# A change to a kernel

A Trainium2 kernel in Tile. Each change is traced through the code before it is run; then its result is given, and at the end why.

## The inputs

From the reference program:

~~~python
D_MODEL = 2048
BATCH = 1
SEQ = 512
DEPTH = 1
CHUNK = 64
Q_BLOCK = 128
MIX_WIDTH = D_MODEL
DIFF_HEADS = 4
DIFF_QK_DIM = 128
DIFF_V_DIM = 2 * DIFF_QK_DIM
DIFF_WIDTH = DIFF_HEADS * DIFF_V_DIM
GMLP_CHUNK = 128
GMLP_GROUPS = 8
GMLP_GROUP_DIM = 128
GMLP_WIDTH = GMLP_GROUPS * GMLP_GROUP_DIM
IN_DIM = 3 * DIFF_HEADS * 2 * DIFF_QK_DIM // 2 * 2 // 2 * 1 + 0
IN_DIM = 2 * (DIFF_HEADS * 2 * DIFF_QK_DIM) + DIFF_WIDTH + 2 * GMLP_WIDTH
NUM_BUCKETS = 32
MAX_DISTANCE = 128
FFN_HIDDEN = ((8 * D_MODEL // 3 + 255) // 256) * 256
PLE_DIM = 256
EPS = 1e-6
NEG_INF = -1e30
kernel_name = "hybrid_diffattn_gmlp_chunk_causal_block"
_drawn_inputs = setup_inputs
def setup_inputs(seed: int = 0) -> dict:
    key = jax.random.key(seed)
    ks = jax.random.split(key, 24)
    f32 = jnp.float32
    nrm = lambda k, shape, s: jax.random.normal(k, shape, f32) * s
    gain = lambda k, shape: 1.0 + 0.05 * jax.random.normal(k, shape, f32)
    return {
        "x": jax.random.normal(ks[0], (BATCH, SEQ, D_MODEL), f32),
        "p": jax.random.normal(ks[1], (DEPTH, BATCH, SEQ, PLE_DIM), f32),
        "w_in": nrm(ks[2], (DEPTH, D_MODEL, IN_DIM), D_MODEL ** -0.5),
        "w_out": nrm(ks[3], (DEPTH, MIX_WIDTH, D_MODEL), MIX_WIDTH ** -0.5),
        "attn_norm_g": gain(ks[4], (DEPTH, D_MODEL)),
        "ffn_norm_g": gain(ks[5], (DEPTH, D_MODEL)),
        "final_norm_g": gain(ks[6], (D_MODEL,)),
        "lambda_q1": nrm(ks[7], (DEPTH, DIFF_QK_DIM), 0.1),
        "lambda_k1": nrm(ks[8], (DEPTH, DIFF_QK_DIM), 0.1),
        "lambda_q2": nrm(ks[9], (DEPTH, DIFF_QK_DIM), 0.1),
        "lambda_k2": nrm(ks[10], (DEPTH, DIFF_QK_DIM), 0.1),
        "subln_g": gain(ks[11], (DEPTH, DIFF_V_DIM)),
        "rel_bias": nrm(ks[12], (NUM_BUCKETS, DIFF_HEADS), 0.2),
        "gmlp_ln_g": gain(ks[13], (DEPTH, GMLP_WIDTH)),
        "gmlp_ln_b": nrm(ks[14], (DEPTH, GMLP_WIDTH), 0.02),
        "gmlp_ws": nrm(ks[15], (DEPTH, GMLP_GROUPS, GMLP_CHUNK, GMLP_CHUNK), GMLP_CHUNK ** -0.5),
        "gmlp_b": gain(ks[16], (DEPTH, GMLP_GROUPS, GMLP_CHUNK)),
        "ffn_w1": nrm(ks[17], (DEPTH, D_MODEL, FFN_HIDDEN), D_MODEL ** -0.5),
        "ffn_w3": nrm(ks[18], (DEPTH, D_MODEL, FFN_HIDDEN), D_MODEL ** -0.5),
        "ffn_w2": nrm(ks[19], (DEPTH, FFN_HIDDEN, D_MODEL), FFN_HIDDEN ** -0.5),
        "pl_w_up": nrm(ks[20], (DEPTH, PLE_DIM, D_MODEL), PLE_DIM ** -0.5),
        "pl_w_gate": nrm(ks[21], (DEPTH, D_MODEL, D_MODEL), D_MODEL ** -0.5),
    }
def setup_inputs(seed=0):
    import zlib
    import numpy as np
    out = dict(_drawn_inputs(seed))
    spreads = {}
    factors = {'lambda_k1': 3.912,
     'lambda_q2': 3.816,
     'gmlp_ln_g': 3.485,
     'gmlp_ln_b': 8.0,
     'gmlp_b': 3.154,
     'ffn_norm_g': 3.08,
     'subln_g': 4.478}
    for name, (base, spread) in spreads.items():
        noise = np.random.default_rng([zlib.crc32(name.encode()), seed]).standard_normal(out[name].shape)
        drawn = base * np.exp(spread * noise) if base else spread * noise
        out[name] = __import__('jax').numpy.asarray(drawn.astype(out[name].dtype))
    for name, factor in factors.items():
        out[name] = (out[name] * factor).astype(out[name].dtype)
    return out
~~~

## The kernel

This version passes the check below. Parts that the changes do not touch are left out, as marked.

~~~python
import math
from contextlib import ExitStack, nullcontext
import numpy as np
import concourse.bass as bass
import concourse.tile as tile
from concourse import mybir
from concourse.masks import make_identity
from concourse._compat import with_exitstack
F32 = mybir.dt.float32
F32R = mybir.dt.float32r
AF = mybir.ActivationFunctionType
ALU = mybir.AluOpType
AX = mybir.AxisListType
PSUM = bass.MemoryType.PSUM
DRAM = bass.MemoryType.DRAM
P = 128
D = 2048
T = 512
KT = D // P
# ... lines 20 to 23 left out
HID = 5632
HT = HID // P
EPS = 1e-6
NEG = -1e30
CK = 4
SKEW = 2
AHEAD = 4
# ... lines 31 to 36 stand in the diff
TAB = 3 * P
BIAS_W = 5 * P
EDGES = (8, 12, 16, 23, 32, 46, 64, 91)
def bucket(rel):
# ... lines 41 to 51 stand in the diff
    nc = tc.nc
    const = ctx.enter_context(tc.tile_pool(name="const", bufs=1))
    sm = ctx.enter_context(tc.tile_pool(name="sm", bufs=4))
    dr = ctx.enter_context(tc.tile_pool(name="dr", bufs=1, space=DRAM))
    pt = ctx.enter_context(tc.tile_pool(name="pt", bufs=2, space=PSUM))
    ctx.enter_context(tc.tile_pool(name="pad", side="right", bufs=1)).tile([P, 24], F32, name="pad")
    ident = const.tile([P, P], F32, name="ident")
    make_identity(nc, ident)
# ... lines 60 to 63 left out
    gain = const.tile([P, 2, KT], F32, name="gain")
# ... lines 65 to 67 left out
    side, bias = [], []
# ... lines 69 to 76 left out
    def drain_side():
        while side:
            tick()
    recent, loaded, product = [], [], []
    def behind():
        stack = ExitStack()
        for i in recent + product:
            stack.enter_context(tc.issue_after(i.ins))
        return stack
    def following(fn, *a):
        with behind():
            fn(*a)
    def split(dst, src, scale=None):
        hi, lo = dst
        if scale is None:
            recent[:] = (nc.scalar.copy(out=hi, in_=src),
                         nc.vector.tensor_tensor(out=lo, in0=src, in1=hi.bitcast(F32),
                                                 op=ALU.subtract))
        else:
            nc.scalar.activation(hi, src, AF.Copy, scale=scale)
            nc.vector.scalar_tensor_tensor(out=lo, in0=src, scalar=scale, in1=hi.bitcast(F32),
                                           op0=ALU.mult, op1=ALU.subtract)
    def pool(name, side=None, **kw):
        return tc.tile_pool(name=name, side=side, reuse_waits="tile", **kw)
    wraw = 3
    def load_w(src, n):
        raw = rp.tile([P, CK, 256], F32, name="raw", bufs=wraw)
        hi = wp.tile([P, CK, 256], F32R, name="whi", bufs=2)
        lo = wp.tile([P, CK, 256], F32R, name="wlo", bufs=2)
# ... lines 106 to 108 left out
    def gemm(w, op, evac, pg, before=None):
        nk = w.shape[1]
        ps = pg.tile([P, 2, T], F32, name="ps")
        for k0 in range(0, nk, CK):
            n = min(CK, nk - k0)
            with tc.high_priority(PRIO):
                hi, lo = load_w(w[:, k0:k0 + n], n)
            if before:
                before(k0)
            for j in range(n):
                k = k0 + j
                for m in range(2):
                    ms = slice(m * P, (m + 1) * P)
                    for i, (a, b) in enumerate(((hi, 0), (hi, 1), (lo, 0))):
                        nc.tensor.matmul(ps[:, m], lhsT=a[:, j, ms], rhs=op[k][:, b],
                                         start=k == 0 and i == 0,
                                         stop=k == nk - 1 and i == 2)
                if j % 2 or n < CK:
                    tick()
        for m in range(2):
            evac(m, ps[:, m])
    def op_tile(pool):
        return pool.tile([P, 2, T], F32R, name="op", bufs=KT)
    def seven(o):
        return lambda i, x, s: o[:, i, x, s * P:(s + 1) * P]
    def moving7(pool, bufs, tmp, src, scales):
        t = tmp.tile([P, 8, 256], F32, name="t8", bufs=1)
        for i, (u, v) in enumerate(((slice(0, 8, 7), scales[0]), (slice(5, 7), scales[1]))):
            nc.scalar.activation(t[:, u], src[:, i].rearrange("p (n q) -> p n q", n=2), AF.Copy,
                                 scale=v)
        for o, x, y, f in ((1, 7, 6, ALU.add), (2, 1, 0, ALU.subtract), (4, 0, 7, ALU.subtract),
                           (3, 5, 2, ALU.subtract)):
            nc.vector.tensor_tensor(t[:, o], t[:, x], t[:, y], op=f)
# ... lines 142 to 175 stand in the diff
            return pp.tile([P, 2, T], F32, name="c", bufs=3)
        def later(n, fn, *a):
            todo.setdefault(now + n, []).append((fn, a))
        def load(pool, src, name, bufs):
            t = pool.tile([P, 2, T], F32, name=name, bufs=bufs)
# ... lines 181 to 211 stand in the diff
            if i == 0:
                sub(held[c][0], held[c][1], x)
            elif i == 2:
                sub(held[c][1], held[c][2], held[c][1])
            elif i == 5:
                sub(held[c][0], x, held[c][0])
            return o
        acc, ready, kept = {}, {}, []
        ahead = 2
# ... lines 221 to 236 stand in the diff
                    for k, x, y in order:
# ... lines 238 to 252 stand in the diff
            def multiply(s, c, whi, wlo, p):
                for e in range(2):
# ... lines 255 to 325 stand in the diff
                return
            h = int(n == "c21")
            for s in range(2):
                nc.scalar.activation(t[:, s], (acc if h else t)[:, s], AF.Silu,
                                     scale=r[0][:, 2 * h + s:2 * h + s + 1])
# ... lines 331 to 339 stand in the diff
            self.first = True
            self.n = n
        def add(self, src, tp, bufs=2, tag="aT"):
            if self.first:
                nc.scalar.activation(self.acc, src, AF.Square)
                self.first = False
            else:
                sq = tp.tile([P, T], F32, name="sq", tag=tag, bufs=bufs)
                nc.scalar.activation(sq, src, AF.Square)
                nc.gpsimd.tensor_tensor(self.acc, self.acc, sq, op=ALU.add)
        def token(self):
            with behind():
                return self._token()
        def _token(self):
            ps = pt.tile([P, T], F32, name="pt")
            for t in range(4):
                nc.tensor.matmul(ps[:, t:t + 1], lhsT=self.acc[:, t * P:(t + 1) * P],
                                 rhs=ones[:, 0:1], start=True, stop=True)
            r = const.tile([P, 4], F32, name="rt")
            rsqrt(ps[:, 0:4], 4, self.n, r)
            return r
# ... lines 361 to 372 left out
    xop, xs, rt = [], [], []
    zqk = dr.tile([3, P, 2, T], F32, name="zqk")
    zg = dr.tile([2, 2, P, 2, T], F32, name="zg")
    with pool("osm", bufs=1) as osm:
        pcp, pap, pbp = (pool(n, side="right", bufs=1) for n in ("p0", "p1", "p2"))
        pc, pa, pb = pcp.__enter__(), pap.__enter__(), pbp.__enter__()
        pp = ctx.enter_context(ppp := ExitStack()).enter_context(
            pool("ppx", bufs=1, space=PSUM))
        rms = Rms(D, pc.tile([P, T], F32, name="acc"))
# ... lines 382 to 399 left out
            t = pa.tile([P, 4, 256], F32, name="t4")
# ... lines 401 to 408 left out
        def stationary(c, o):
            def at(i, x, s):
                if 0 < i < 5:
                    return o[:, i - 1, x, s * P:(s + 1) * P]
                n = s + (2 if i == 6 else 0)
                return xop[2 * c + (i > 0)][:, x, n * P:(n + 1) * P]
            return at
        load_x(1)
        ps = [pp.tile([P, 2, T], F32, name="c", bufs=3) for _ in range(3)]
        def load_w4(src):
            raw = pb.tile([P, CK, 256], F32, name="raw", bufs=3)
            hi = pa.tile([P, CK, 256], F32R, name="whi", bufs=2)
            lo = pa.tile([P, CK, 256], F32R, name="wlo", bufs=2)
# ... lines 422 to 436 left out
        sop = []
# ... lines 438 to 448 left out
        for k0 in range(0, KT, CK):
            hi, lo = load_w4([([(slice(0, CK), w_in[1, :, k0:k0 + CK])], slice(0, CK))])
            if k0 == 0:
                store(0, "c21")
                store(1, "c12")
            for j in range(CK):
                products(ps[2], hi, lo, j, k0 + j)
        store(2, "c21")
        pbp.__exit__(None, None, None)
        pap.__exit__(None, None, None)
        pcp.__exit__(None, None, None)
# ... lines 460 to 466 stand in the diff
            u, f = int(n[1]) - 1, int(n[2]) - 1
            for s in range(2):
                nc.scalar.activation(t[:, s], (t if acc is None else acc)[:, s],
                                     AF.Copy if g else AF.Gelu_apprx_tanh,
                                     scale=rt[0][:, 2 * u + s:2 * u + s + 1])
# ... lines 472 to 480 stand in the diff
    rp = wp = wpp.__enter__()
    pscp = pool("psc", bufs=1, space=PSUM)
    psc = pscp.__enter__()
    pgp = pool("pg", bufs=2, space=PSUM)
    pg = pgp.__enter__()
    pa = pool("pa", side="right", bufs=2)
    hp = pa.__enter__()
    def pair():
        return hp.tile([P, 2, T], F32, name="z", bufs=8)
# ... lines 490 to 521 left out
        ps = pt.tile([P, T], F32, name="pt")
        nc.tensor.matmul(ps, lhsT=ones, rhs=diag.rearrange("p t q -> p (t q)"), start=True,
                         stop=True)
        nc.scalar.copy(out=rb, in_=ps)
# ... lines 526 to 545 left out
            ps = pt.tile([P, T], F32, name="pt")
# ... lines 547 to 566 left out
    def mixed_tile():
        return hp.tile([P, T], F32, name="mixed", tag="mixed", bufs=KT)
    def scaled(dst):
        def evac(m, ps):
            nc.vector.tensor_tensor(dst[:, m], ps, rb, op=ALU.mult)
        return evac
    def attention(h, qT, kT):
# ... lines 574 to 576 left out
        for i in range(4):
# ... lines 578 to 597 left out
            at = hp.tile([P, T], F32, name="at")
# ... lines 599 to 603 left out
            ps = pt.tile([P, T], F32, name="pt")
# ... lines 605 to 609 left out
            po = pt.tile([P, T], F32, name="pt")
# ... lines 611 to 614 left out
            on = hp.tile([P, 256], F32, name="on")
# ... lines 616 to 621 left out
            ps = pt.tile([P, T], F32, name="pt")
# ... lines 623 to 644 left out
            ps = pt.tile([P, T], F32, name="pt")
# ... lines 646 to 660 left out
    held = []
# ... lines 662 to 676 left out
    for j in range(4):
        zu = pair()
        gemm(w_in[8 + j], xop, scaled(zu), pg)
        gated(j, zu)
    drain_side()
    mop = []
    for k in range(KT):
        o = op_tile(opa)
        split((o[:, 0], o[:, 1]), mixed[k])
        mop.append(o)
# ... lines 687 to 706 stand in the diff
            xr = hq.tile([P, T], F32, name="xr")
            nc.gpsimd.dma_start(out=xr, in_=xT[:, 2 * j + m])
            nc.vector.tensor_tensor(ho[:, m], ps, xr, op=ALU.add)
            if j < KP - 1:
# ... lines 711 to 860 stand in the diff
        with behind() if g and not ends else nullcontext():
            nc.scalar.activation(t, src, AF.Sigmoid)
        nc.vector.tensor_tensor(t, t, o, op=ALU.mult)
        end = nc.vector.tensor_tensor(t, t, h, op=ALU.add)
        if not ends:
            later(2 if g else 1, both, t, u, f)
            return
        if n == "c11":
            both(t, u, f)
        else:
            squares(t, u, f, half)
        with tc.issue_after(end.ins):
            for fn in waiting:
                fn()
        waiting.clear()
        scale = final(u, *([half] if half in (0, 1) else []))
        if half == 0:
            waiting.append(scale)
# ... lines 879 to 889 stand in the diff
    def squares(t, u, f, s):
        tc.keep_in_program_order(nc.scalar.activation(
            pt.tile([P, T], F32, name="pt"), t, AF.Square,
# ... lines 893 to 900 stand in the diff
        scaled_up.add((u, f))
        t = res[u, f]
        nc.vector.tensor_tensor(t, t, gains_b[0][:, f:f + 1].broadcast_to([P, 2, T]), op=ALU.mult)
    def final(u, *half):
        half = half or range(2)
        i, n = 2 * u + half[0], len(half)
        ss = sm.tile([P, 2], F32, name="fs", bufs=2)
        nc.vector.tensor_reduce(out=ss[:, :n], in_=ssq[:, i:i + n], axis=AX.X, op=ALU.add)
        r = rsqrt(ss[:, :n], n, D)
        def scale():
            for f in (0, 2, 1, 3):
                t = res[u, f]
                for e, s in enumerate(half):
                    if (u, f) in scaled_up:
                        nc.scalar.activation(t[:, s], t[:, s], AF.Copy, scale=r[:, e:e + 1])
                    else:
                        nc.vector.scalar_tensor_tensor(out=t[:, s], in0=t[:, s],
                                                       scalar=r[:, e:e + 1],
                                                       in1=gains_b[2][:, f - 2],
                                                       op0=ALU.mult, op1=ALU.mult)
# ... lines 921 to 940 stand in the diff
    return np.ascontiguousarray(a.T.reshape(-1, P, a.shape[0]).transpose(1, 0, 2))
def _weight(w):
    k, m = w.shape
    return np.ascontiguousarray(w.reshape(k // P, P, m // 256, 256).transpose(2, 1, 0, 3))
def _weight_nat(w):
    k, m = w.shape
    t = w.reshape(k // P, P, m // T, T).transpose(2, 1, 0, 3)
    return np.ascontiguousarray(t).reshape(m // T, P, k // P * 2, 256)
def _weight7(w1, w3):
# ... lines 950 to 955 stand in the diff
    a = {k: np.asarray(v) for k, v in inputs.items()}
    onehot = np.zeros((NB, TAB), np.float32)
# ... lines 958 to 964 stand in the diff
        "w_in": _weight(np.concatenate([w_in[:, :2 * GW], w_in[:, 3 * GW:4 * GW]], axis=1)),
        "w_vg": _weight7(*(np.concatenate([w_in[:, n * GW + h * T:n * GW + (h + 1) * T]
# ... lines 967 to 975 stand in the diff
        "subg": _features(a["subln_g"][0]),
        "lam_v": np.stack([a["lambda_q1"][0], a["lambda_k1"][0], a["lambda_q2"][0],
# ... lines 978 to 995 left out
~~~

## The check

Each version is built for the chip and then run in the instruction-level simulator with its race detector on. The run must end, and the outputs must be finite and agree with the reference within bounds. A version can fail by a data race, a semaphore race, a deadlock, NaN or inf, wrong values, a read of memory that it has not written, or a refusal by the build. The simulator fills memory that was never written with NaN and refuses most reads of bytes that still belong to an earlier tile. Tile gives a tile its slot at its first write; tiles of one tag take their slots in the order in which the code first writes them, while other ready work may be reordered; a deadlock over slots is found when the kernel is built. The race detector takes semaphore waits and drains, with what follows from them, as order. Queue order serves between TensorE's matmuls and transposes, except in the row-tile case below; on another engine it does not order a compute instruction's write after an earlier compute instruction's read, whatever the distance. It also counts as data races, when nothing orders them, two engines on one PSUM bank and 32-partition quadrant, reads included; two matmuls from different row tiles of one tiling mode into one bank and quadrant; and two Pool instructions in which different Q7 cores both read or both write the same 16 partitions, the cores being counted from each operand's start partition. A wait on an engine's compute instruction covers its earlier compute instructions. Most reads of SBUF or PSUM bytes last written under another tensor's name are refused, padding included.

## Change 1, to the kernel above

~~~diff
--- before.py
+++ after.py
@@ -31,6 +31,7 @@
 EARLY = 5
 RAWS = 4
 PRIO = 80
+LEAD = 4
 FIRST = 4
 XB = 12
 KP = KT // 2
@@ -41,11 +42,22 @@
     n = abs(rel)
     b = n if n < 8 else 7 + sum(n >= e for e in EDGES)
     return b + (NB // 2 if rel > 0 else 0)
-class Lazy:
-    def __init__(self, items, base):
-        self.items, self.base = items, base
-    def __getitem__(self, i):
-        return self.items[self.base + i]
+class Phase:
+    def __init__(self, w=None, groups=(), op=None, done=None, late=False, pre=None, plain=None,
+                 at=None, order=None):
+        self.order = order
+        self.w, self.groups, self.op, self.done, self.late = w, groups, op, done, late
+        self.pre, self.plain, self.at = pre, plain, at or {}
+        self.steps = [(self, -1, f, 0) for f in range(plain[1].shape[0])] if plain else []
+        self.first = []
+        for g, (_, _, kw) in enumerate(groups):
+            self.first.append(len(self.steps))
+            for lead, lag in ((0, 1), (2, 3), (4, 5), (6, None)):
+                for c in range(kw + (lag is not None)):
+                    if c < kw:
+                        self.steps.append((self, g, lead, c))
+                    if lag is not None and c:
+                        self.steps.append((self, g, lag, c - 1))
 @with_exitstack
 def block_kernel(ctx: ExitStack, tc: tile.TileContext, out, xT, pT, w_in, w_vg, w_out, w13, w2,
                  w_up, w_gate, gains, fgain, subg, lam_v, rel_bias, onehot, lng, lnb, wsT, bsp):
@@ -142,34 +154,18 @@
         o = pool.tile([P, 7, 2, 256], F32R, name="op7", bufs=bufs)
         nc.scalar.copy(out=o[:, :, 0], in_=t[:, 0:7])
         nc.vector.tensor_tensor(o[:, :, 1], t[:, 0:7], o[:, :, 0].bitcast(F32), op=ALU.subtract)
-        return seven(o)
-    def moving7_plain(pool, tmp, src):
-        a11, a21, a12, a22 = (src[:, i, n:n + 256] for i in range(2) for n in (0, 256))
-        t, v = tmp(), tmp()
-        for o, x, y, f in ((t[:, 0], a21, a22, ALU.add), (t[:, 1], t[:, 0], a11, ALU.subtract),
-                           (v[:, 0], a12, t[:, 1], ALU.subtract),
-                           (v[:, 1], a11, a21, ALU.subtract)):
-            nc.vector.tensor_tensor(o, x, y, op=f)
-        o = pool.tile([P, 7, 2, 256], F32R, name="op7", bufs=1)
-        split((o[:, 0, 0], o[:, 0, 1]), a11)
-        split((o[:, 1:3, 0], o[:, 1:3, 1]), t)
-        split((o[:, 3:5, 0], o[:, 3:5, 1]), v)
-        split((o[:, 5:7, 0], o[:, 5:7, 1]), src[:, 1].rearrange("p (n q) -> p n q", n=2))
-        return seven(o)
-    def winograd(rp, hp, bp, tp, pp, op, w, late, done, at, extra=None, nraw=3, nhalf=3):
-        ng = w.shape[0]
-        steps = []
-        if extra:
-            eop, ew, evac = extra
-            steps = [(-1, f, 0) for f in range(ew.shape[0])]
-        kw = KP // 2
-        for g in range(ng):
-            for lead, lag in ((0, 1), (2, 3), (4, 5), (6, None)):
-                for c in range(kw + (lag is not None)):
-                    if c < kw:
-                        steps.append((g, lead, c))
-                    if lag is not None and c:
-                        steps.append((g, lag, c - 1))
+        return o
+    def sums7(at, eng):
+        for o, x, y, f in ((1, 7, 6, ALU.add), (4, 0, 7, ALU.subtract), (2, 1, 0, ALU.subtract),
+                           (3, 5, 2, ALU.subtract)):
+            eng.tensor_tensor(at(o), at(x), at(y), op=f)
+    def stream(rp, hp, bp, tp, pp, phases, nraw=3, nhalf=3, kmax=KP // 2):
+        steps = [s for f in phases for s in f.steps]
+        at, n = {}, 0
+        for f in phases:
+            for k, v in f.at.items():
+                at.setdefault(n + k, []).extend(v)
+            n += len(f.steps)
         todo = {}
         now = 0
         def bank():
@@ -181,31 +177,33 @@
             with tc.high_priority(PRIO):
                 nc.sync.dma_start(out=t, in_=src)
             return t
-        def raw(g, b, c, name="raw"):
-            src = w[g, :, b, 2 * c:2 * c + 2]
-            return load(bp, src, name, kw) if b == 1 else load(rp, src, name, nraw)
+        def raw(f, g, b, c, name="raw"):
+            n, k, _ = f.groups[g]
+            c = f.order[c] if f.order else c
+            src = f.w[n, :, b, k + 2 * c:k + 2 * c + 2]
+            return load(bp, src, name, kmax) if b == 1 else load(rp, src, name, nraw)
         def sub(o, x, y):
             nc.vector.tensor_tensor(o, x, y, op=ALU.subtract)
         held = {}
-        def halves(i=0, c=0):
+        def halves(late=False, c=0):
             return tuple(
-                (bp.tile([P, 2, T], F32R, name=n, tag="b12", bufs=kw) if i == 6 and late and
-                 c >= nhalf else hp.tile([P, 2, T], F32R, name=n, bufs=nhalf)) for n in ("whi", "wlo"))
-        def prepare(g, i, c):
+                (bp.tile([P, 2, T], F32R, name=n, tag="b12", bufs=kmax) if late and c >= nhalf
+                 else hp.tile([P, 2, T], F32R, name=n, bufs=nhalf)) for n in ("whi", "wlo"))
+        def prepare(f, g, i, c):
             if g < 0:
-                x = load(rp, ew[i], "raw", nraw)
+                x = load(rp, f.plain[1][i], "raw", nraw)
             elif i == 0:
-                x = raw(g, 0, c)
-                t1 = tp.tile([P, 2, T], F32, name="t1", bufs=kw)
-                held[c] = [t1, raw(g, 1, c, "b12")]
+                x = raw(f, g, 0, c)
+                t1 = tp.tile([P, 2, T], F32, name="t1", bufs=kmax)
+                held[c] = [t1, raw(f, g, 1, c, "b12")]
             elif i == 2:
-                held[c].append(raw(g, 3, c))
+                held[c].append(raw(f, g, 3, c))
                 sub(held[c][0], held[c][2], held[c][0])
             elif i == 5:
-                x = raw(g, 2, c)
+                x = raw(f, g, 2, c)
             if g >= 0 and i not in (0, 5):
                 x = held[c][{1: 0, 2: 0, 3: 2, 4: 1, 6: 0}[i]]
-            o = halves(i if g == ng - 1 else 0, c)
+            o = halves(f.late and g == len(f.groups) - 1 and i == 6, c)
             split(o, x)
             if g < 0:
                 return o
@@ -221,16 +219,20 @@
         def prepare_step(n):
             with tc.high_priority(PRIO) if n < FIRST * ahead else nullcontext():
                 ready[n] = prepare(*steps[n])
+            if n + LEAD < len(steps) and steps[n + LEAD][0].pre:
+                f, *a = steps[n + LEAD]
+                f.pre(*a)
         for n in range(len(steps) + ahead):
             now = n - ahead
-            plain = now >= 0 and steps[now][0] < 0
+            plain = now >= 0 and steps[now][1] < 0
             if n < len(steps) and not plain:
                 prepare_step(n)
             if now < 0:
                 continue
-            g, i, c = steps[now]
+            f, g, i, c = steps[now]
             if plain:
-                kept = ready.pop(now)
+                eop, _, evac = f.plain
+                halfs = ready.pop(now)
                 for s in range(2):
                     p = bank()
                     order = [(k, x, y) for y in range(2) for k in range(2) for x in range(2 - y)]
@@ -238,15 +240,15 @@
                         for t in range(2):
                             u = 2 * s + t
                             product[:] = [nc.tensor.matmul(
-                                p[:, t], lhsT=eop[k][x][:, u * P:(u + 1) * P], rhs=kept[y][:, k],
+                                p[:, t], lhsT=eop[k][x][:, u * P:(u + 1) * P], rhs=halfs[y][:, k],
                                 start=(k, x, y) == order[0], stop=(k, x, y) == order[-1])]
                     evac(i, s, p)
-                kept = []
                 if n < len(steps):
                     prepare_step(n)
                 for fn, a in at.pop(now, []) + todo.pop(now, []):
                     fn(*a)
                 continue
+            kw = f.groups[g][2]
             whi, wlo = ready.pop(now)
             if c == 0:
                 acc[i] = bank() if i in (0, 1, 5) else acc.pop(i - 2)
@@ -255,71 +257,71 @@
                     k = 2 * c + e
                     for x, y in ((0, whi), (1, whi), (0, wlo)):
                         product[:] = [nc.tensor.matmul(
-                            p, lhsT=op[k](i, x, s), rhs=y[:, e],
+                            p, lhsT=f.op(g, k)(i, x, s), rhs=y[:, e],
                             start=k == 0 and i in (0, 1, 5) and (x, y) == (0, whi),
-                            stop=k == KP - 1 and y is wlo, skip_group_check=True)]
-            if late and g == ng - 1 and i == 6:
+                            stop=k == 2 * kw - 1 and y is wlo, skip_group_check=True)]
+            if f.late and g == len(f.groups) - 1 and i == 6:
                 kept.append((c, whi, wlo))
                 if c == kw - 1:
                     for s in range(2):
                         for a in kept:
                             multiply(s, *a, acc[i][:, s])
-                        done(g, i, acc[i][:, s], later, s)
+                        f.done(g, i, acc[i][:, s], later, s)
             else:
                 for s in range(2):
                     multiply(s, c, whi, wlo, acc[i][:, s])
                 if c == kw - 1:
-                    done(g, i, acc[i], later)
+                    f.done(g, i, acc[i], later)
             for fn, a in at.pop(now, []) + todo.pop(now, []):
                 fn(*a)
-        def rest():
-            while todo:
-                n = min(todo)
-                for fn, a in todo.pop(n):
-                    fn(*a)
-                if n > now + 2:
-                    yield
-            yield
-        return rest()
+        while todo:
+            for fn, a in todo.pop(min(todo)):
+                fn(*a)
     def add(o, x, y, eng=None):
         (eng or nc.vector).tensor_tensor(o, x, y, op=ALU.add)
-    def combine(tile, finish, urgent=None, last=None):
+    def combine(tile, finish, urgent=None):
         res = {}
-        def new(n):
-            res[n] = tile(n)
+        def new(g, n):
+            res[n] = tile(g, n)
             return res[n]
         def done(g, i, acc, later, s=slice(None)):
             if i < 3:
-                nc.scalar.copy(out=new(("c11", "c22", "c12")[i]), in_=acc)
+                nc.scalar.copy(out=new(g, ("c11", "c22", "c12")[i]), in_=acc)
             elif i < 6:
                 n = ("c12", "c22", "c11")[i - 3]
                 add(res[n], acc, res[n])
-                later(1, following if g == last else (lambda fn, *a: fn(*a)), finish, g, n, res[n],
-                      later)
+                later(1, finish, g, n, res[n], later)
             else:
                 if s in (0, slice(None)):
-                    new("c21")
+                    new(g, "c21")
                 with tc.high_priority(10 * PRIO) if g == urgent else nullcontext():
                     finish(g, "c21", res["c21"], later, s, acc)
         return done
-    def swiglu(ev, r, gd):
+    def swiglu(ev, sp, r, gs):
         c = {}
         def gate(n, m, h):
             for s in range(2):
                 nc.vector.scalar_tensor_tensor(out=n[:, s], in0=n[:, s], in1=m[:, s],
                                                scalar=r[0][:, 2 * h + s:2 * h + s + 1],
                                                op0=ALU.mult, op1=ALU.mult)
-        def turn(g, q, c12, c22):
+        def turn(q, c12, c22):
             ps = pt.tile([P, T], F32, name="pt")
             for t in range(4):
                 nc.tensor.transpose(ps[:, t * P:(t + 1) * P],
                                     (c12, c22)[t // 2][:, t % 2, q * P:(q + 1) * P], ident)
             if q % 2 == 0:
-                c["t"] = gl.tile([P, 2, T], F32, name="gl", bufs=2)
-            nc.scalar.copy(out=c["t"][:, q % 2], in_=ps)
-            if q % 2:
-                nc.scalar.dma_start(out=gd[4 * g + q - 1:4 * g + q + 1].rearrange("k p t -> p k t"),
-                                    in_=c["t"])
+                c[q] = sp[0].tile([P, 8, 256], F32, name="t8", bufs=2)
+            nc.scalar.copy(out=c[q // 2 * 2][:, 5:7] if q % 2 else c[q][:, 0:8:7],
+                           in_=ps.rearrange("p (n q) -> p n q", n=2))
+        def spread(j, q):
+            t = c[q]
+            sums7(lambda n: t[:, n], nc.gpsimd)
+            for n in range(0, 7, 2):
+                m = min(2, 7 - n)
+                o = (ev[0].tile([P, 2, 2, 256], F32R, name="o7", tag="c21", bufs=1) if n % 4 else
+                     sp[0].tile([P, 2, 2, 256], F32R, name="o7", bufs=1))
+                split((o[:, :m, 0], o[:, :m, 1]), t[:, n:n + m])
+                nc.gpsimd.dma_start(out=gs[j, :, n:n + m], in_=o[:, :m].bitcast(F32))
         def finish(g, n, t, later, s=None, acc=None):
             c[n] = t
             if n not in ("c11", "c21"):
@@ -331,9 +333,10 @@
             later(1, gate, c["c22" if h else "c12"], t, h)
             if h:
                 for q in range(4):
-                    later(3 + q, turn, g, q, c["c12"], c["c22"])
-        return combine(lambda n: ev[0].tile([P, 2, T], F32, name=n, bufs=1), finish,
-                       last=HT // 4 - 1)
+                    later(3 + q, turn, q, c["c12"], c["c22"])
+                for q in range(2):
+                    later(5 + 3 * q, spread, 2 * g + q, 2 * q)
+        return combine(lambda g, n: ev[0].tile([P, 2, T], F32, name=n, bufs=1), finish)
     class Rms:
         def __init__(self, n, acc):
             self.acc = acc
@@ -460,7 +463,7 @@
         cbp = pool("cb", side="right", bufs=1)
         cb = cbp.__enter__()
         z = {}
-        def result(n):
+        def result(g, n):
             z[n] = (ca if n in ("c12", "c21") else cb).tile([P, 2, T], F32, name=n)
             return z[n]
         def finish_z(g, n, t, later, s=None, acc=None):
@@ -472,9 +475,9 @@
             if not g:
                 nc.gpsimd.dma_start(out=zg[u, f], in_=t)
         with pool("w7x", bufs=1) as w7, pool("b7x", bufs=1) as b7:
-            for _ in winograd(w7, w7, b7, b7, pp, sop, w_vg, False, combine(result, finish_z),
-                              {2: [(lambda: rt.append(rms.token()), ())]}):
-                pass
+            stream(w7, w7, b7, b7, pp, [Phase(
+                w_vg, [(g, 0, KP // 2) for g in range(2)], lambda g, k: sop[k],
+                combine(result, finish_z), at={2: [(lambda: rt.append(rms.token()), ())]})])
         ppp.close()
     rt = rt[0]
     wpp = pool("wpa", bufs=2)
@@ -687,20 +690,30 @@
     pa.__exit__(None, None, None)
     cbp.__exit__(None, None, None)
     cap.__exit__(None, None, None)
-    hd = dr.tile([KP, P, 2, T], F32, name="hd")
-    gd = dr.tile([HT, P, T], F32, name="gd")
-    gl = ctx.enter_context(pool("gl", side="right", bufs=1))
-    sap = pool("sa", side="right", bufs=1)
-    sa = sap.__enter__()
+    gs = dr.tile([HT // 2, P, 7, 2, 256], F32, name="gs")
+    hnat = dr.tile([4, 2, P, 2, T], F32, name="hnat")
+    upd = dr.tile([4, 2, P, 2, T], F32, name="upd")
+    sa = ctx.enter_context(pool("sa", side="right", bufs=1))
     pbp = pool("pb", side="right", bufs=2)
     hp = pbp.__enter__()
     pcp = pool("pc", side="right", bufs=2)
     hq = pcp.__enter__()
-    rms = Rms(D, gl.tile([P, 2, T], F32, name="gl", bufs=2)[:, 0])
-    fop = []
+    rms = Rms(D, hp.tile([P, T], F32, name="acc", bufs=1))
+    sop = []
     kept = []
     def ffn_op(pool, bufs, j, t):
-        fop.append(moving7(pool, bufs, hp, t, [gain[:, 1, k:k + 1] for k in (2 * j, 2 * j + 1)]))
+        sop.append(moving7(pool, bufs, hp, t, [gain[:, 1, k:k + 1] for k in (2 * j, 2 * j + 1)]))
+    def to_natural(j, t):
+        for u in range(2):
+            ps = pt.tile([P, T], F32, name="pt")
+            for n in range(4):
+                nc.tensor.transpose(ps[:, n * P:(n + 1) * P],
+                                    t[:, n % 2, (2 * u + n // 2) * P:(2 * u + n // 2 + 1) * P],
+                                    ident)
+            o = hp.tile([P, 2, 256], F32, name="hn", bufs=2)
+            nc.scalar.copy(out=o, in_=ps.rearrange("p (t q) -> p t q", t=2))
+            nc.gpsimd.dma_start(out=hnat[j // 2, u, :, :, (j % 2) * 256:(j % 2 + 1) * 256], in_=o)
+            yield
     for j in range(KP):
         ho = hp.tile([P, 2, T], F32, name="ho", bufs=KP - EARLY)
         def evac(m, ps):
@@ -711,150 +724,166 @@
                 rms.add(ho[:, m], hq, 1)
         left = []
         gemm(w_out[j], mop, evac if j < KP - 1 else lambda *a: left.append(a), pg)
+        drain_side()
         if j < EARLY:
             ffn_op(sa, EARLY, j, ho)
         else:
             kept.append((j, ho))
         if j < KP - 1:
-            nc.gpsimd.dma_start(out=hd[j], in_=ho)
+            side.append(to_natural(j, ho))
     wpp.__exit__(None, None, None)
     opp.__exit__(None, None, None)
-    with pool("b7", bufs=1) as b7, pool("t7", bufs=1) as t7, pool("w7", bufs=1) as w7, \
-            ExitStack() as more:
-        r, ev = [], []
-        upd = dr.tile([4, 2, P, 2, T], F32, name="upd")
-        pop = []
-        pr = gl.tile([P, 2, T], F32, name="gl", bufs=2)
+    b7, t7, w7 = (ctx.enter_context(pool(n, bufs=1)) for n in ("b7", "t7", "w7"))
+    r, ev, sp, ev2 = [], [], [], []
+    pop = [[], []]
+    def load_p(high=False):
+        pr = b7.tile([P, 2, T], F32, name="pr", tag="b12", bufs=KP // 2)
         nc.sync.dma_start(out=pr, in_=pT)
+        o = [t7.tile([P, 2, T], F32R, name="pop", tag="t1", bufs=KP // 2) for _ in range(2)]
         for k in range(2):
-            pop.append([t7.tile([P, T], F32R, name="pop", tag="t1", bufs=KP // 2)
-                        for _ in range(2)])
+            pop[k][:] = [o[k][:, x] for x in range(2)]
+            with tc.high_priority(PRIO) if high else nullcontext():
+                split(pop[k], pr[:, k])
+    load_p(True)
+    with tc.issue_after(recent[1].ins):
+        for a in left:
+            evac(*a)
+    side.append(to_natural(KP - 1, ho))
+    pcp.__exit__(None, None, None)
+    pgp.__exit__(None, None, None)
+    pscp.__exit__(None, None, None)
+    sb = ctx.enter_context(pool("sb", bufs=1))
+    pp = ctx.enter_context(pool("pp", bufs=1, space=PSUM))
+    def evac_u(f0, tile):
+        def evac(f, s, ps):
+            o = tile(s)
             with tc.high_priority(PRIO):
-                split(pop[k], pr[:, k])
-        with tc.issue_after(recent[1].ins):
-            for a in left:
-                evac(*a)
-        nc.gpsimd.dma_start(out=hd[KP - 1], in_=ho)
-        pcp.__exit__(None, None, None)
-        pgp.__exit__(None, None, None)
-        pscp.__exit__(None, None, None)
-        sb = more.enter_context(pool("sb", bufs=1))
-        pp = more.enter_context(pool("pp", bufs=1, space=PSUM))
-        def evac_u(f, s, ps):
-            for t in range(2):
-                o = b7.tile([P, T], F32, name="up", tag="b12", bufs=KP // 2)
-                with tc.high_priority(PRIO):
-                    nc.vector.tensor_copy(out=o, in_=ps[:, t])
-                nc.scalar.dma_start(out=upd[f, s, :, t], in_=o)
-        def swap():
-            pbp.__exit__(None, None, None)
-            evp = pool("ev", side="right", bufs=1)
-            ev.extend([evp.__enter__(), evp])
-        def late(*a):
-            with behind():
-                ffn_op(*a)
-        def last_squares():
-            with behind():
-                for m in range(2):
-                    rms.add(kept[-1][1][:, m], b7, KP // 2, "b12")
-        at = {}
-        for n, fn, *a in ((0, last_squares), (2, lambda: r.append(rms.token())), (4, swap),
-                          *((i, late, sb, KP - EARLY, *a) for i, a in enumerate(kept))):
-            at.setdefault(n, []).append((fn, a))
-        rest = winograd(w7, w7, b7, t7, pp, fop, w13, False, swiglu(ev, r, gd), at,
-                        (pop, w_up, evac_u))
-    pgp = pool("pg2", bufs=2, space=PSUM)
-    pg = pgp.__enter__()
-    wraw = 2
-    lower = []
-    def stack(name):
-        lower.append(pool(name, bufs=1))
-        return lower[-1].__enter__()
-    rp, ga, gc, wp, pu, gb = (stack(n) for n in ("rpb", "goa", "goc", "wpb", "pu", "gob"))
-    gsp = [pool(f"gs{i}", side="right", bufs=1) for i in range(2)]
-    gs = [a.__enter__() for a in gsp]
-    nk = HT // 4
-    gop = []
-    hT = []
-    hop = []
-    hnat = dr.tile([4, 2, P, 2, T], F32, name="hnat")
-    ph = None
-    def load_g(n):
-        for k in range(len(gop), n, 2):
-            t = gl.tile([P, 2, T], F32, name="gl", bufs=2) if ph or k == 2 else \
-                gs[k // 2 % 2].tile([P, 2, T], F32, name="gs")
-            nc.gpsimd.dma_start(out=t, in_=gd[k:k + 2].rearrange("k p t -> p k t"))
+                for t in range(2):
+                    (nc.vector.tensor_copy if t else nc.scalar.copy)(out=o[:, t], in_=ps[:, t])
+            nc.scalar.dma_start(out=upd[f0 + f, s], in_=o)
+        return evac
+    def swap():
+        drain_side()
+        pbp.__exit__(None, None, None)
+        ev.append(ctx.enter_context(pool("ev", side="right", bufs=1)))
+        spp = pool("sp", side="right", bufs=1)
+        sp.extend([spp.__enter__(), spp])
+    def late(*a):
+        with behind():
+            ffn_op(*a)
+    def last_squares():
+        with behind():
+            for m in range(2):
+                rms.add(kept[-1][1][:, m], b7, KP // 2, "b12")
+    def jobs(*items):
+        d = {}
+        for n, fn, *a in items:
+            d.setdefault(n, []).append((fn, a))
+        return d
+    up1 = Phase(plain=(pop, w_up[0:2], evac_u(0, lambda s: b7.tile(
+        [P, 2, T], F32, name="up", tag="b12", bufs=KP // 2))), at=jobs(
+            (0, last_squares), (0, late, sb, KP - EARLY, *kept[0]),
+            (1, late, sb, KP - EARLY, *kept[1]), (1, lambda: r.append(rms.token())),
+            (2, late, sb, KP - EARLY, *kept[2]), (3, swap)))
+    up_proj = Phase(w13, [(g, 0, KP // 2) for g in range(HT // 4)], lambda g, k: seven(sop[k]),
+                    swiglu(ev, sp, r, gs))
+    kws = (4, 4, 3)
+    h = {}
+    def load_h(u, f):
+        t = ev[0].tile([P, 2, T], F32, name=f"c{u + 1}{f + 1}", bufs=1) if f < 2 else \
+            ev2[0].tile([P, 2, T], F32, name="d", bufs=4)
+        nc.gpsimd.dma_start(out=t, in_=hnat[f, u])
+        h[u, f] = t
+    def open_ev2():
+        sp[1].__exit__(None, None, None)
+        ev2.append(ctx.enter_context(pool("ev2", side="right", bufs=1)))
+        for f in (2, 3):
+            for u in range(2):
+                load_h(u, f)
+    def load_s(g, i, c):
+        if g % 2 == 0:
+            k = 2 * sum(kws[:g // 2]) + 2 * c
             for e in range(2):
-                u = (k + e) % (nk + 1)
-                p, n = (ga, 2) if u < 2 else (gb, 6) if u < 8 else (gc, nk - 7)
-                o = p.tile([P, 2, T], F32R, name="gop", bufs=n)
-                with tc.high_priority(PRIO) if k < 4 else nullcontext():
-                    split((o[:, 0], o[:, 1]), t[:, e])
-                gop.append(o)
-    def gate_op(tmp):
-        j = len(hop)
-        s7 = ctx.enter_context(pool(f"s{j}", side="right", bufs=1))
-        hop.append(moving7_plain(s7, tmp, hT[j]))
-    def to_natural(j, hn):
-        for u in range(2):
+                nc.sync.dma_start(out=sop[2 * c + e][:, i].bitcast(F32), in_=gs[k + e, :, i])
+    def done2(g, i, acc, later, s=slice(None)):
+        u, f = ((0, 0), (1, 1), (0, 1), (0, 1), (1, 1), (0, 0), (1, 0))[i]
+        f += g % 2 * 2
+        with tc.high_priority(PRIO):
+            add(h[u, f], acc, h[u, f])
+        if g > 3 and i > 2:
+            nc.gpsimd.dma_start(out=hnat[f, u], in_=h[u, f])
+    place = {0: 6, 1: 7, 2: 0, 3: 1, 6: 2, 7: 3, 4: 4, 5: 5}
+    order = (0, 1, 3, 2)
+    t7g = {}
+    def turn_h(j, a):
+        if a == "tg":
+            t = (ev2[0].tile([P, 4, 256], F32, name="tg", bufs=1),
+                 b7.tile([P, 4, 256], F32, name="tg", tag="b12", bufs=KP // 2))
+        else:
+            t = [ev[0].tile([P, 4, 256], F32, name=n, bufs=1) for n in ("c11", "c21")]
+        t7g[j] = t
+        for e in range(2):
             ps = pt.tile([P, T], F32, name="pt")
-            for t in range(2):
-                for e in range(2):
-                    i = 2 * t + e
-                    nc.tensor.transpose(ps[:, i * P:(i + 1) * P],
-                                        hT[j][:, e, (2 * u + t) * P:(2 * u + t + 1) * P], ident)
-            o = hn()
-            nc.scalar.copy(out=o, in_=ps.rearrange("p (t q) -> p t q", t=2))
-            nc.scalar.dma_start(out=hnat[j // 2, u, :, :, (j % 2) * 256:(j % 2 + 1) * 256], in_=o)
-            yield
-    side.append(rest)
-    for b in range(4):
-        for j in range(KP):
-            def before(k0):
-                nonlocal ph
-                if b == 0 and j == 0 and k0 == 8:
-                    drain_side()
-                    gsp[1].__exit__(None, None, None)
-                    gsp[0].__exit__(None, None, None)
-                    ev[1].__exit__(None, None, None)
-                    sap.__exit__(None, None, None)
-                    ph = ctx.enter_context(pool("ph", side="right", bufs=1))
-                if b == 0 and k0 == 8:
-                    t = ph.tile([P, 2, T], F32, name="hT", bufs=KP)
-                    with tc.issue_after(loaded[0].ins):
-                        nc.sync.dma_start(out=t, in_=hd[j])
-                    hT.append(t)
-                if b == 0 and j == 0:
-                    load_g(min(nk + 1, k0 + 2 * CK))
-                elif b < 3 and j == KP - 1:
-                    load_g((b + 1) * nk + k0)
-                elif b > 0 and j == 0:
-                    load_g(min(HT, (b + 1) * nk + 1))
-                if b == 3 and 0 < j < 7 and k0 == 0:
-                    gate_op(lambda: pu.tile([P, 2, 256], F32, name="t4", bufs=2))
-            def evac2(m, ps):
-                nc.vector.tensor_tensor(hT[j][:, m], ps, hT[j][:, m], op=ALU.add)
-            gemm(w2[j, :, b * nk:(b + 1) * nk], Lazy(gop, b * nk), evac2, pg, before)
-            if b == 3 and j < KP - 1:
-                side.append(to_natural(j, lambda: pu.tile([P, 2, 256], F32, name="hn", bufs=2)))
-    drain_side()
-    for a in reversed(lower):
-        a.__exit__(None, None, None)
-    pgp.__exit__(None, None, None)
-    w7, b7, v7, t7 = (ctx.enter_context(pool(n, bufs=1)) for n in ("w7g", "b7g", "v7g", "t7g"))
-    pp = ctx.enter_context(pool("ppg", bufs=1, space=PSUM))
+            for n in range(4):
+                nc.tensor.transpose(ps[:, n * P:(n + 1) * P], h[n // 2, j // 2][
+                    :, n % 2, (j % 2) * 256 + e * P:(j % 2) * 256 + (e + 1) * P], ident)
+            ps = ps.rearrange("p (n q) -> p n q", n=2)
+            if e:
+                nc.scalar.copy(out=t[1][:, 1:3], in_=ps)
+            else:
+                nc.scalar.copy(out=t[0][:, 0], in_=ps[:, 0])
+                nc.scalar.copy(out=t[1][:, 3], in_=ps[:, 1])
+    def sum_h(j, eng):
+        sums7(lambda n: t7g[j][n // 4][:, n % 4], eng)
+    def split_h(j, n):
+        o, t = sop[place[j]], t7g[j][n]
+        if n:
+            split((o[:, 4:7, 0], o[:, 4:7, 1]), t[:, 0:3])
+        else:
+            split((o[:, 0:4, 0], o[:, 0:4, 1]), t)
+    n5 = 133
+    dve, gps = nc.vector, nc.gpsimd
+    down = Phase(w2, [(m, 2 * sum(kws[:n]), kw) for n, kw in enumerate(kws) for m in range(2)],
+                 lambda g, k: seven(sop[k]), done2, pre=load_s, at=jobs(
+                     (1, load_h, 0, 0), (1, load_h, 1, 0), (6, load_h, 0, 1), (6, load_h, 1, 1),
+                     (12, open_ev2),
+                     (n5 + 1, turn_h, 0, "tg"), (n5 + 2, sum_h, 0, gps),
+                     (n5 + 3, split_h, 0, 0), (n5 + 3, split_h, 0, 1),
+                     (n5 + 4, turn_h, 1, "tg"), (n5 + 5, sum_h, 1, gps),
+                     (n5 + 6, split_h, 1, 0), (n5 + 6, split_h, 1, 1),
+                     (n5 + 8, turn_h, 2, "tg"), (n5 + 9, sum_h, 2, gps),
+                     (n5 + 10, turn_h, 3, "c"), (n5 + 11, sum_h, 3, gps),
+                     (n5 + 13, split_h, 2, 0), (n5 + 14, split_h, 3, 0),
+                     (n5 + 17, load_p),
+                     (n5 + 18, split_h, 2, 1), (n5 + 18, turn_h, 6, "tg"),
+                     (n5 + 19, split_h, 3, 1), (n5 + 19, sum_h, 6, gps), (n5 + 19, turn_h, 7, "c"),
+                     (n5 + 20, sum_h, 7, dve), (n5 + 20, split_h, 6, 0)))
+    up2 = Phase(plain=(pop, w_up[2:4], evac_u(2, lambda s: ev[0].tile(
+        [P, 2, T], F32, name=("c12", "c22")[s], bufs=1))), at=jobs(
+            (0, split_h, 6, 1), (0, split_h, 7, 0), (0, split_h, 7, 1),
+            (0, turn_h, 4, "tg"), (0, sum_h, 4, gps),
+            (1, turn_h, 5, "c"), (1, sum_h, 5, dve),
+            (1, split_h, 4, 0), (1, split_h, 4, 1)))
+    assert down.first[5] == n5
     res = {}
     ssq = const.tile([P, 4, 4], F32, name="ssq")
+    ahead = {}
+    def spare(p, n):
+        return sop[p][:, n:n + 2].bitcast(F32).rearrange("p i x q -> p i (x q)")
+    def load_last(u, f, p):
+        ahead[u, f] = [spare(p + n, 0) for n in range(2)]
+        for t, d in zip(ahead[u, f], (upd, hnat)):
+            nc.sync.dma_start(out=t, in_=d[f, u])
     def finish(g, n, t, later, half=None, acc=None):
         u, f = int(n[1]) - 1, 2 * g + int(n[2]) - 1
         res[u, f] = t
         src = t if acc is None else acc
         if half in (0, 1):
-            t, (o, h) = t[:, half], (x[:, half] for x in ahead[u])
-        elif g and n == "c11":
-            o, h = ahead[u]
+            t, (o, h) = t[:, half], (x[:, half] for x in ahead[u, f])
+        elif g:
+            o, h = ahead[u, f]
         else:
-            o, h = (gl.tile([P, 2, T], F32, name="gl", bufs=2) for _ in range(2))
+            o, h = (ev2[0].tile([P, 2, T], F32, name="d", bufs=4) for _ in range(2))
             nc.sync.dma_start(out=o, in_=upd[f, u])
             nc.sync.dma_start(out=h, in_=hnat[f, u])
         ends = g and n in ("c11", "c21")
@@ -879,11 +908,6 @@
         else:
             scale()
     waiting = []
-    ahead = {}
-    def load_last(u, pool, tag, bufs):
-        ahead[u] = [pool.tile([P, 2, T], F32, name="last", tag=tag, bufs=bufs) for _ in range(2)]
-        for t, d in zip(ahead[u], (upd, hnat)):
-            nc.sync.dma_start(out=t, in_=d[2, u])
     def both(t, u, f):
         for s in range(2):
             squares(t[:, s], u, f, s)
@@ -893,8 +917,8 @@
             accum_out=ssq[:, 2 * u + s, f:f + 1]))
     gains_b = {}
     scaled_up = set()
-    def load_gains(f, pool, tag, bufs):
-        gains_b[f] = t = pool.tile([P, 2, T], F32, name="gb", tag=tag, bufs=bufs)
+    def load_gains(f):
+        gains_b[f] = t = spare(0, 2) if f else ev2[0].tile([P, 2, T], F32, name="d", bufs=4)
         nc.scalar.dma_start(out=t, in_=fgain[f * T:(f + 2) * T].partition_broadcast(P).rearrange(
             "p (a q) -> p a q", a=2))
     def scale_up(u, f):
@@ -921,20 +945,19 @@
                 nc.sync.dma_start(out=out[:, i:i + n, f * T:(f + 1) * T],
                                   in_=t[:, half[0]:half[0] + n])
         return scale
-    def spare():
-        return t7.tile([P, 2, 256], F32, name="t4", tag="t1", bufs=KP // 2)
-    last = to_natural(KP - 1, lambda: gl.tile([P, 2, 256], F32, name="gl", bufs=2))
-    for _ in winograd(w7, v7, b7, t7, pp, hop, w_gate, True,
-                      combine(lambda n: ph.tile([P, 2, T], F32, name="hT", bufs=KP), finish, 1),
-                      {0: [(gate_op, (spare,))] * 2,
-                       2: [(following, (next, last))], 3: [(following, (next, last))],
-                       29: [(load_gains, (0, ph, "hT", KP))],
-                       36: [(scale_up, (0, 0))], 38: [(scale_up, (0, 1))],
-                       40: [(scale_up, (1, 0))], 41: [(scale_up, (1, 1))],
-                       46: [(load_last, (0, b7, "b12", KP // 2))],
-                       51: [(load_last, (1, w7, "raw", 3))],
-                       50: [(load_gains, (2, gl, "gl", 2))]}, nhalf=2):
-        pass
+    def result(g, n):
+        return ev2[0].tile([P, 2, T], F32, name="d", bufs=4) if g else \
+            ev[0].tile([P, 2, T], F32, name=n, bufs=1)
+    gate = Phase(w_gate, [(g, 0, KP // 2) for g in range(2)],
+                 lambda g, k: seven(sop[place[2 * order[k // 2] + k % 2]]),
+                 combine(result, finish, 1), True, order=order, at=jobs(
+                     (0, split_h, 5, 0), (0, split_h, 5, 1),
+                     (29, load_gains, 0),
+                     (36, scale_up, 0, 0), (38, scale_up, 0, 1),
+                     (40, scale_up, 1, 0), (41, scale_up, 1, 1),
+                     (38, load_last, 0, 3, 0), (42, load_last, 1, 3, 2),
+                     (46, load_last, 0, 2, 4), (48, load_gains, 2), (50, load_last, 1, 2, 6)))
+    stream(w7, w7, b7, t7, pp, [up1, up_proj, down, up2, gate])
 def _features(a):
     return np.ascontiguousarray(a.reshape(-1, P).T)
 def _tokens(a):
@@ -950,6 +973,9 @@
     k, m = w1.shape
     t = np.stack([w1, w3]).reshape(2, k // 256, 2, P, m // T, T).transpose(4, 3, 2, 0, 1, 5)
     return np.ascontiguousarray(t.reshape(m // T, P, 4, k // 256, T))
+def _halves(w):
+    t = w.reshape(w.shape[0], -1, 2, T).transpose(0, 2, 1, 3)
+    return [t[:, n].reshape(w.shape[0], -1) for n in range(2)]
 def kernel(**inputs):
     import concourse.bacc as bacc
     from concourse.bass_utils import run_bass_kernel_spmd
@@ -958,7 +984,6 @@
     for c in range(TAB - 1):
         onehot[bucket(c - 2 * P + 1), c] = 1.0
     w_in = a["w_in"][0]
-    wg = a["pl_w_gate"][0].reshape(D, 2, 2, T).transpose(0, 2, 1, 3)
     arrays = {
         "xT": _tokens(a["x"][0]),
         "pT": _tokens(a["p"][0, 0]),
@@ -967,9 +992,9 @@
                                            for n in (4, 2)], axis=1) for h in range(2))),
         "w_out": _weight(a["w_out"][0]),
         "w13": _weight7(a["ffn_w1"][0], a["ffn_w3"][0]),
-        "w2": _weight(a["ffn_w2"][0]),
+        "w2": _weight7(*_halves(a["ffn_w2"][0])),
         "w_up": _weight_nat(a["pl_w_up"][0]).reshape(4, P, 2, T),
-        "w_gate": _weight7(wg[:, 0].reshape(D, -1), wg[:, 1].reshape(D, -1)),
+        "w_gate": _weight7(*_halves(a["pl_w_gate"][0])),
         "gains": np.ascontiguousarray(np.stack([
             _features(a["attn_norm_g"][0]), _features(a["ffn_norm_g"][0])], axis=1)),
         "fgain": np.ascontiguousarray(a["final_norm_g"]),
~~~

### Trace

1. Hunks, in order.
- `LEAD = 4` is new, and `Lazy` gives way to `Phase`, which lists steps `(phase, g, i, c)`.
- `moving7` returns the tile `o`; `moving7_plain` goes; `sums7` is new.
- `winograd` becomes `stream`: one loop over several phases, merged `at`, a `pre` hook, `kmax` slots.
- `combine` passes `g` to `tile`. `swiglu` gains `sp` and `gs`, with `turn` filling `t8` and `spread` making seven pieces and storing them to DRAM `gs`.
- The z phase is wrapped in `Phase`.
- The w_out section writes `hnat` through `to_natural`; `hd`, `gd`, `gl` go.
- The FFN, down projection, up2 and gate become phases. The pools are `sa, sb, b7, t7, w7, ev, sp, ev2, pp`, and tags `c11..c22`, `b12`, `t1`, `d`, `tg` are shared.
- The second gains load and the last loads use `spare` views of `sop`. Host side: `_halves`, and `w2` goes through `_weight7`.

2. Step counts. One group has pairs (0,1), (2,3), (4,5) of 2·kw steps each and 6 of kw, so 7·kw. up1 has 2 steps, since `w_up[0:2]` has two rows. up_proj has 11 groups of 28, so 308 steps, and down begins at D = 310. Down groups have kw 4, 4, 4, 4, 3, 3, so `first[5]` = 112 + 21 = 133. `assert down.first[5] == n5` holds.

3. Is `sop` long enough when first read? `late` appends entry 5 at step 0, entry 6 at step 1 and entry 7 at step 2. up_proj reads `sop[4]`, `sop[5]` at (0,2), step 5, and `sop[6]`, `sop[7]` at (0,3), step 7. The lambda looks the entry up when called. `swap` runs at step 5 (its key is 3 with base 0, so step 3), and the first use of `ev[0]` is the `c11` copy at step 7. Correction inside this step: `swap` is at 3. It drains `to_natural(7)` before closing `pb`, so `ho` and `hn` are still there.

4. Seven sums. `moving7` puts a11 in slot 0, a21 in 7, a12 in 5 and a22 in 6. `sums7` gives 1 = a21+a22, 4 = a11−a21, 2 = slot1−a11, 3 = a12−slot2, with each source made first. `turn` with even q fills `0:8:7` (slots 0 and 7), odd q fills `5:7`. `turn_h` puts slot 7 at `t[1][:, 3]`, which `t7g[j][n // 4][:, n % 4]` addresses for n = 7. The arithmetic agrees.

5. Does `load_s` overwrite pieces still being read? It runs in `prepare_step(n)` for step n+4, so six steps ahead of `now`. For down group 0, i=0, `now` = D−6 is up_proj (5,2); the remaining steps read pieces 5 and 6 while pieces 0 and 1 arrive. For group 4, i=0 lands while group 3 is at pieces 5 and 6. Nothing is lost, given that Tile holds the DMA for earlier matmuls.

6. `done2` indices. i = 0..6 map to c11, c22, c12, c12, c22, c11, c21 as (u, f), matching `combine`. Even g goes to f 0 and 1, odd g to 2 and 3. The `hnat` stores, `g > 3 and i > 2`, come after each final add.

7. Gate ordering. `order = (0, 1, 3, 2)` is applied to the weight chunk in `raw` and to the operand through `place[2 * order[k // 2] + k % 2]`; both name feature pair 2·order[c]+e. `split_h(2, 0)` at n5+13 writes pieces 0..3 of `sop[0]` after group 5 has passed i=3 (its step 11), and `split_h(2, 1)` at +18 follows (6,0). These agree.

8. Tags in `ev`, each with `bufs=1`: which tiles take `c21`, in code order? The candidates are:
- swiglu's `c21`, from `new(g, "c21")`;
- `spread`: `ev[0].tile([P, 2, 2, 256], F32R, name="o7", tag="c21", bufs=1) if n % 4`, so n = 2 and n = 6;
- `load_h`: `name=f"c{u + 1}{f + 1}"`, where `load_h(1, 0)` gives `c21`;
- later `turn_h(.., "c")` and the gate's result.

Within up_proj, a middle group such as g=5: its last step is s, `finish` for c21 runs at s, `gate` at s+1, `turn` at s+3..s+6, `spread` at s+5 and s+8. The next group's c21 comes at s+28, so the `o7` tiles are all released by then. That is sound.

9. The last group, g=10. Its i=6, c=3 is step D−1 = 309, so `finish` for c21 is at 309.
- `later(1, gate, ...)`: 310 = D.
- `later(3 + q, turn, ...)`: D+2, D+3, D+4, D+5.
- `later(5 + 3 * q, spread, 2 * g + q, 2 * q)`: `spread(20, 0)` at D+4, `spread(21, 2)` at D+7.

The down phase has `(1, load_h, 0, 0), (1, load_h, 1, 0)`, at D+1. So the code writes `h[1, 0]` into `c21` at D+1, ahead of four `o7` tiles of tag `c21` at D+4 and D+7. The author moved `load_h(·, 1)` to 6, past `turn` at D+5, which protects c12 and c22, but c21 is taken at D+1.

10. When is that slot free again? `h[1, 0]` is read and written by `done2` with i=6 in groups 0, 2 and 4 (`add(h[u, f], acc, h[u, f])`), stored to `hnat` in group 4, and read by `turn_h(0)` and `turn_h(1)` at n5+1 and n5+4. Its release therefore follows the end of group 4, at D+132.

Do those accesses depend on the waiting `o7`? Group 4 has kw = 3 and `k = 2 * sum(kws[:g // 2]) + 2 * c` = 16 + 2c; with c=2 it loads `gs[20]` and `gs[21]`, pieces i = 0..6. Pieces 2, 3 and 6 of those rows are written only by `nc.gpsimd.dma_start(out=gs[j, :, n:n + m], in_=o...)` for n = 2 and 6, whose source is the `o7` in `c21`.

The chain is: `o7` of `spread(20)` waits for `h[1, 0]` to be released; the release waits for group 4's c21 add; that add waits for matmuls on `sop[4]` and `sop[5]`; those wait for the loads of `gs[20]`, `gs[21]`; those wait for the store from `o7`. It is a closed cycle.

11. Could first-write order break it? Tiles of one tag are first written in code order, so `o7` cannot take `c21` before `h[1, 0]`. Swapping is excluded, and there is one slot. Another slot for `o7` exists in `sp` only for n = 0 and 4. Could `finish` shift `spread` earlier? It needs `turn` output, `turn` needs `gate(c22, c21)`, and the printed delays put that after D+1. The cycle stays.

12. `open_ev2` at D+12 also closes `sp`, whose `t8` and `o7` belong to `spread(21)`; that would be held too. The `b12` and `t1` counts at the tail were also followed: g5 has three `b12` raws plus one `tg`, four slots; `t1` has three plus `pop`, whose second tile takes the slot freed by (6,0). No second cycle shows there.

13. Weighing. The values, indices and `sop` reuse hold as far as the printed lines show. The cycle over the single `c21` slot is certain on every schedule, being fixed by code order, and slot deadlocks are found at build, before any data is computed. The forecast is that the build reports a deadlock, with `o7` (or the work behind it) waiting for tag `c21` held by the `load_h(1, 0)` tile.

Verdict before the run: it deadlocks (chance of passing: 5 in 100).

### Result

The version deadlocked.

~~~text
DeadlockException: Deadlock detected!
Tile o7_11792 (needed by I-11793, InstTensorCopy from kernel.py::104) is waiting for a slot of tag 'c21' of pool 'ev' (bufs=1); all of that tag's slots are held by c21_11701.
Tile b12_12772 (needed by I-12773, InstDMACopy from kernel.py::178) is waiting for a slot of tag 'b12' (without tag= or offset=, a tile's tag is its name) of pool 'b7' (bufs=4); all of that tag's slots are held by b12_12254, b12_12276, b12_12316, b12_12355.
Tile whi_12467 (needed by I-12469, InstTensorCopy from kernel.py::104) is waiting for a slot of tag 'whi' (without tag= or offset=, a tile's tag is its name) of pool 'w7' (bufs=3); all of that tag's slots are held by whi_12410, whi_12430, whi_12448.
Tile raw_12586 (needed by I-12587, InstDMACopy from kernel.py::178) is waiting for a slot of tag 'raw' (without tag= or offset=, a tile's tag is its name) of pool 'w7' (bufs=3); all of that tag's slots are held by raw_12427, raw_12464, raw_12500.
If the tiles on a line above must be live at the same time, raise bufs= for their tag or give some of them another tag.
  line 1016, in kernel: with tile.TileContext(nc) as tc:
~~~

## Trying a fix

Steps 9 and 10 found it: `c21_11701` is the `load_h(1, 0)` tile of D+1, and `o7_11792` is a later `spread` tile in the single `c21` slot of `ev`. The load must follow `spread(21, 2)` at D+7; key 8 does so.

~~~diff
--- before.py
+++ after.py
@@ -846,6 +846,6 @@
     down = Phase(w2, [(m, 2 * sum(kws[:n]), kw) for n, kw in enumerate(kws) for m in range(2)],
                  lambda g, k: seven(sop[k]), done2, pre=load_s, at=jobs(
-                     (1, load_h, 0, 0), (1, load_h, 1, 0), (6, load_h, 0, 1), (6, load_h, 1, 1),
-                     (12, open_ev2),
+                     (1, load_h, 0, 0), (6, load_h, 0, 1), (6, load_h, 1, 1),
+                     (8, load_h, 1, 0), (12, open_ev2),
                      (n5 + 1, turn_h, 0, "tg"), (n5 + 2, sum_h, 0, gps),
                      (n5 + 3, split_h, 0, 0), (n5 + 3, split_h, 0, 1),
~~~

All four `o7` tiles of the last group now precede `h[1, 0]` in `c21`, and its first use is `done2` with i = 6 at D+27. No tile is added and `sp` can close at 12. The `b12`, `whi` and `raw` waits should vanish with the blocked `o7`. The remaining risk is a hidden fault in the later phases: a race, a tail slot count or wrong values, none of which has yet been run. Chance of passing: 72 in 100.

The patched version was refused by the build.

~~~text
DOES NOT COMPILE: [INTERNAL_ERROR] [NCC_INLA001] Unhandled exception with message: === BIR verification failed ===
Reason: Instruction output is consumed by FP32r matmult I-5225 but is not rounded to FP32r
Instruction: I-15933
Opcode: DMACopy
Instruction Source: (DMACopy: I-15933)Source Kernel "kernel:"File "kernel.py",line 922
Output index: 0
Argument AP:
Access Pattern: [[3584,128],[1,1024]]
Offset: 1024
Memory Location: {op7_3969}@SB<0,157568>(128x14336)#Internal DebugInfo: <op7_3969||[128, 7, 2, 256]>
[cut]
~~~

### A second try, on top of the first

The deadlock is gone; the build now shows a fault that it hid. The message, cut at its end, names DMACopy I-15933 into `op7_3969`, row 3584 = 7 * 2 * 256, with offset 1024 and 1024 elements: pieces 2 and 3. Only `load_gains(2)` writes that run by DMA: `spare(0, 2)` of `sop[0]`, which the change introduced. `load_s` moves 512 elements, and `load_last` starts at offset 0. The gains are plain F32 from the input `fgain`, and matmul I-5225 reads that tile as FP32r. The check does not look at time. The repair needs an F32 home: `b12` has four slots, its last raws are split by step 47, and only the two halves of (6, 3) come later. `load_s` and `load_last` read internal DRAM tiles and are not named, so they likely pass and stay.

~~~diff
--- before.py
+++ after.py
@@ -919,5 +919,6 @@
     scaled_up = set()
     def load_gains(f):
-        gains_b[f] = t = spare(0, 2) if f else ev2[0].tile([P, 2, T], F32, name="d", bufs=4)
+        gains_b[f] = t = b7.tile([P, 2, T], F32, name="gb", tag="b12", bufs=KP // 2) if f else \
+            ev2[0].tile([P, 2, T], F32, name="d", bufs=4)
         nc.scalar.dma_start(out=t, in_=fgain[f * T:(f + 2) * T].partition_broadcast(P).rearrange(
             "p (a q) -> p a q", a=2))
~~~

The gains no longer enter a tile that FP32r matmuls read. At gate step 48 the `b12` raws have had their last split, so one slot goes to the gains and two to the halves prepared at step 53: three of four, with no cycle and no new space. The risk is that the build also refuses the DMA writes of `load_last` or `load_s`, of which it named none, or that the simulator finds a race or wrong values. Chance of passing: 62 in 100.

The patched version passed the check.

The runs confirm both causes: with the first patch the slot deadlock was gone, and with the second the build took the kernel and the check passed, though the patched version was not run on a chip. Both faults are cured for the check. `load_h(1, 0)` comes seven steps later, and the gains hold a `b12` slot instead of reusing `sop[0]`. A tag of its own for `o7` would also break the cycle, at the cost of space; whether that space is free was not tried.

## Why change 1 failed

Tiles of one tag are first written in code order, which the check states, so a one-slot tag must not be taken by a tile whose release depends on the work of the next tile of that tag. Before the change, `ev` held only the `swiglu` tiles, and `hT` came from `ph`, opened after `drain_side()`.

The second rule comes from the build's message: most writes into a tile that an FP32r matmul reads must be rounded to FP32r, though the F32 bitcast loads of `load_s` and `load_last` passed. It was applied to a write that comes after the matmul in the code. Before the change, the gains of `load_gains` went to F32 tiles of `ph` and `gl`.

On a chip. The build stops while the instructions are being ordered, so no program exists and nothing reaches a chip.

The trace in hindsight. Steps 9 and 10 decided it, and both recount correctly.

Step 12's remark that `sp` "would be held too" follows from the code and likely closes a shorter cycle. `open_ev2` closes `sp` at D+12 while its `t8` tiles still wait for the `o7` splits. The `d` tiles loaded there, which probably take over that place, are what `done2` of down group 1 adds into, so group 1 would stall well before group 4.

The other three waits of the first message went away with the first patch, so they were knock-on. Step 12's finding of no second cycle at the tail agrees with both runs.

The trace never followed the `spare` views, where the second fault lay. Step 13's statement that the `sop` reuse holds is therefore false: the build refuses the gains in `sop[0]`. The F32 bitcast loads of `load_s` and `load_last` into `sop` stand unchanged in the patched version, which passed. So the build does not refuse every DMA of F32 data into such a tile, and the runs do not show what sets the gains apart; that they come straight from an input is only a likely reason.

To carry over. When phases are merged into one stream and a single-slot tag is shared across their boundary, list that tag's first writes in code order, delayed jobs included. Then check that no earlier tile's last use needs data that a later tile of the tag must produce. When a matmul operand's tile is reused for other data, check its dtype rule for every writer too, whatever the time of the write.
